# A change to a kernel

A Trainium2 kernel in raw Bass. Each change is traced through the code before it is run; then its result is given, and at the end why.

## The inputs

From the reference program:

~~~python
D_MODEL = 1024
BATCH = 1
SEQ = 256
DEPTH = 1
DEC_BATCH = 8
DEC_SEQ = 16
PAST_LEN = 256
CHUNK = 64
META = 16
HEAD_DIM = 64
MIX_WIDTH = D_MODEL
FOX_WIDTH = MIX_WIDTH // 2
FOX_HEADS = FOX_WIDTH // HEAD_DIM
DIFF_WIDTH = MIX_WIDTH - FOX_WIDTH
DIFF_HEADS = DIFF_WIDTH // (2 * HEAD_DIM)
N_IN = 3 * FOX_WIDTH + FOX_HEADS + 3 * DIFF_WIDTH
SPLITS = [int(i) for i in np.cumsum([FOX_WIDTH, FOX_WIDTH, FOX_WIDTH, FOX_HEADS, DIFF_WIDTH, DIFF_WIDTH, DIFF_WIDTH])[:-1]]
ROPE_THETA = 10000.0
Q_BLOCK = 128
N_EXPERTS = 32
TOP_K = 4
D_FF = D_MODEL
SWIGLU_LIMIT = 7.0
SWIGLU_ALPHA = 1.702
MOE_BLOCK = 128
RMS_EPS = 1e-6
FORGET_BIAS_INIT = 3.0
GAIN_NOISE = 0.01
LAMBDA_STD = 0.1
ROUTER_BIAS_STD = 0.01
BIAS_STD = 0.01
kernel_name = 'fox_diff_hybrid_stream_step'
F32 = jnp.float32
_drawn_inputs = setup_inputs
def setup_inputs(seed: int = 0) -> dict:
    key = jax.random.key(seed)
    ks = iter(jax.random.split(key, 32))
    def normal(shape, scale=1.0):
        return scale * jax.random.normal(next(ks), shape, F32)
    def gain(shape):
        return 1.0 + GAIN_NOISE * normal(shape)
    return {
        'x_prompt': normal((BATCH, SEQ, D_MODEL)),
        'x_sample': normal((DEC_BATCH, DEC_SEQ, D_MODEL)),
        'cache_fox_k': normal((DEPTH, DEC_BATCH, PAST_LEN, FOX_HEADS, HEAD_DIM)),
        'cache_fox_v': normal((DEPTH, DEC_BATCH, PAST_LEN, FOX_HEADS, HEAD_DIM)),
        'cache_fox_logf': jax.nn.log_sigmoid(FORGET_BIAS_INIT + normal((DEPTH, DEC_BATCH, PAST_LEN, FOX_HEADS))),
        'cache_diff_k': normal((DEPTH, DEC_BATCH, PAST_LEN, DIFF_HEADS, 2 * HEAD_DIM)),
        'cache_diff_v': normal((DEPTH, DEC_BATCH, PAST_LEN, DIFF_HEADS, 2 * HEAD_DIM)),
        'meta_tokens': normal((META, D_MODEL)),
        'attn_norm': gain((DEPTH, D_MODEL)),
        'w_in': normal((DEPTH, D_MODEL, N_IN), D_MODEL ** -0.5),
        'b_forget': FORGET_BIAS_INIT + normal((DEPTH, FOX_HEADS), 0.1),
        'fox_q_norm': gain((DEPTH, HEAD_DIM)),
        'fox_k_norm': gain((DEPTH, HEAD_DIM)),
        'diff_q_norm': gain((DEPTH, HEAD_DIM)),
        'diff_k_norm': gain((DEPTH, HEAD_DIM)),
        'lambda_q1': normal((DEPTH, HEAD_DIM), LAMBDA_STD),
        'lambda_k1': normal((DEPTH, HEAD_DIM), LAMBDA_STD),
        'lambda_q2': normal((DEPTH, HEAD_DIM), LAMBDA_STD),
        'lambda_k2': normal((DEPTH, HEAD_DIM), LAMBDA_STD),
        'diff_out_norm': gain((DEPTH, 2 * HEAD_DIM)),
        'w_out': normal((DEPTH, MIX_WIDTH, D_MODEL), MIX_WIDTH ** -0.5),
        'ffn_norm': gain((DEPTH, D_MODEL)),
        'w_router': normal((DEPTH, D_MODEL, N_EXPERTS), D_MODEL ** -0.5),
        'b_router': normal((DEPTH, N_EXPERTS), ROUTER_BIAS_STD),
        'w_gate_up': normal((DEPTH, N_EXPERTS, D_MODEL, 2 * D_FF), D_MODEL ** -0.5),
        'b_gate_up': normal((DEPTH, N_EXPERTS, 2 * D_FF), BIAS_STD),
        'w_down': normal((DEPTH, N_EXPERTS, D_FF, D_MODEL), D_FF ** -0.5),
        'b_down': normal((DEPTH, N_EXPERTS, D_MODEL), BIAS_STD),
    }
def setup_inputs(seed=0):
    import zlib
    import numpy as np
    out = dict(_drawn_inputs(seed))
    spreads = {}
    factors = {'fox_q_norm': 8.0,
     'fox_k_norm': 5.135,
     'diff_k_norm': 3.351,
     'b_gate_up': 8.0,
     'b_down': 8.0}
    for name, (base, spread) in spreads.items():
        noise = np.random.default_rng([zlib.crc32(name.encode()), seed]).standard_normal(out[name].shape)
        drawn = base * np.exp(spread * noise) if base else spread * noise
        out[name] = __import__('jax').numpy.asarray(drawn.astype(out[name].dtype))
    for name, factor in factors.items():
        out[name] = (out[name] * factor).astype(out[name].dtype)
    return out
~~~

## The kernel

This version passes the check below. Parts that the changes do not touch are left out, as marked.

~~~python
import concourse.bass as bass
from concourse import mybir
from contextlib import ExitStack
F32 = mybir.dt.float32
I32 = mybir.dt.int32
U32 = mybir.dt.uint32
ACT = mybir.ActivationFunctionType
ALU = mybir.AluOpType
AX = mybir.AxisListType
D = 1024
META, SEQ, BATCH_D, NEW, PAST = 16, 256, 8, 16, 256
HD = 64
# ... lines 13 to 15 left out
P = 128
# ... lines 17 to 21 left out
NTOK = META + SEQ + P
NKEY_P = META + SEQ
NKEY_S = META + PAST + NEW
SLOTS = 64
PAIRS = E // 2
CHUNKS_OVER = 3 * P // SLOTS - 1
PIECES = 12
RING = 8
SLOT_W = 2048
PIECE_W = 4096
# ... lines 32 to 37 left out
def constants():
# ... lines 39 to 47 left out
    before = ((i[:, None] < i[None, :]) * 1.0).astype(np.float32)
# ... lines 49 to 61 left out
    half = HD // 2
# ... lines 63 to 72 left out
def build(nc, io, out):
    ctx = ExitStack()
    with ctx:
        arena_t = ctx.enter_context(nc.sbuf_tensor("arena", [P, 53200], F32))
        arena = arena_t[:, :]
        psum = ctx.enter_context(nc.psum_tensor("psum", [P, 8 * 512], F32))
        banks = [psum[:, 512 * i:512 * (i + 1)] for i in range(8)]
# ... lines 80 to 83 left out
        def at3(off, a, b):
            return at(off, a * b).rearrange("p (a b) -> p a b", a=a)
# ... lines 86 to 89 left out
        base = RING * PIECE_W
        C = {}
# ... lines 92 to 104 left out
        lf_new = at3(take(64), 8, 8)
        lf = at3(take(32), 4, 8)
# ... lines 107 to 110 left out
        stat = at(take(48), 48)
        xeps = stat[:, 36:40]
        nc0 = take(NKEY_P)
        hnT = at3(take(8 * NTOK), 8, NTOK)
        hn0 = cur - 8 * NTOK
        oT = at3(hn0, 8, 3 * P)
        o_rows = at(hn0 + 8 * 3 * P, P)
        a0 = cur
        qT = [at3(a0, 4, SEQ), at3(a0 + 1024, 4, SEQ)]
        kT = [at3(a0 + 2048, 4, NTOK), at3(a0 + 3648, 4, NTOK)]
        qS = [at(a0 + 5248 + 1024 * g, 1024).rearrange("p (j b c) -> p j b c", j=4, b=8) for g in range(2)]
        V = at(a0 + 7296, 2048).rearrange("p (t g n) -> p t g n", t=2, g=2)
        v3 = [at(a0 + 9344 + 1024 * i, 1024).rearrange("p (g n) -> p g n", g=2) for i in range(2)]
# ... lines 124 to 130 stand in the diff
        pT2 = [at3(5 * PIECE_W + 1632 + 768 * i, 2, 384) for i in range(2)]
        assert a0 + 15328 <= 53200
        t0 = a0 + 11392
        sq = at(t0, 512)
# ... lines 135 to 138 left out
        gains = at3(t0 + 3072, 4, HD)
        lamv = at3(t0 + 3328, 4, HD)
        rot = at(t0 + 3584, 256).rearrange("p (t c h) -> p t c h", t=4, c=2)
        ss8 = at3(t0 + 3840, 2, 8)
# ... lines 143 to 146 left out
        nc_p = at(nc0, NKEY_P)
        w_ff = at3(a0 + 9344, 8, 32)
        ffc = at(a0 + 9600, NTOK)
        ffv, ffl = at3(a0 + 10000, 4, 8), at3(a0 + 10032, 4, 8)
# ... lines 151 to 179 left out
        before, places = C["causal"], C["chunk"][:, 0:SLOTS]
# ... lines 181 to 184 left out
        ident = C["ident"]
# ... lines 186 to 204 left out
        bias_done, bias_kept, chunk_kept = sem("bias_done"), sem("bias_kept"), sem("chunk_kept")
# ... lines 206 to 213 left out
        z_scaled, z_T, zT_copied, ff_done = sem("z_scaled"), sem("z_T"), sem("zT_copied"), sem("ff_done")
        gain_ready, zero_ready, meta_v = sem("gain_ready"), sem("zero_ready"), sem("meta_v")
        lg_v, lg_a, lf_ready, lam_v, lam_a, comb_ready = [sem(n) for n in
            ("lg_v", "lg_a", "lf_ready", "lam_v", "lam_a", "comb_ready")]
        kc_T, kc_v, kc_a, kc_g = sem("kc_T"), sem("kc_v"), sem("kc_a"), sem("kc_g")
        scored, maxed, exped, normed, turned, turn_copied, mixed, mix_copied = [sem(n) for n in
# ... lines 220 to 234 left out
        meta0 = len(units)
        units += [(bi, *BLOCKS[bi][1:], 0) for bi in META_BLOCKS]
        units += [(5, *BLOCKS[5][1:], t) for t in (1, 2, 3)]
        NU = len(units)
        def upto(pred, n):
            return sum(1 for x in units[:n] if pred(x))
        def rows_of(u):
            bi, _, _, t = units[u]
# ... lines 243 to 248 left out
        def is_n(x):
# ... lines 250 to 254 left out
        def free_zo(eng, u, o):
            before = o_before(u, o % 2)
            if before:
                i = before[-1]
                if is_n(units[i]):
                    eng.wait_ge(z_T, upto(is_n, i + 1))
# ... lines 261 to 270 left out
        att = [dict(where="p", g=g, j=j, qt=qt, nk=META + P * (qt + 1))
               for j in range(4) for qt in range(2) for g in range(2)]
        NP = len(att)
        att += [dict(where="s", g=g, b=b, nk=NKEY_S, s=2 * b + g) for b in range(BATCH_D) for g in range(2)]
        NA = len(att)
# ... lines 276 to 286 left out
        def S_pair(i):
            return psum[:, 1024 * (i % 2):1024 * (i % 2 + 1)].rearrange("p (a n) -> p a n", a=2)
# ... lines 289 to 332 left out
        def _(sp):
            sp.dma_start(ident, io["consts"][:, 0:P]).then_inc(s_ident, 16)
# ... lines 335 to 340 left out
            def load_first(k0, arrived):
                c0 = BLOCKS[0][0]
                sp.dma_start(slot(k0 // 4).rearrange("p (k n) -> p k n", k=4),
                             io["w_in"][0, P * k0:P * (k0 + 4), c0:c0 + W].rearrange("(k p) n -> p k n", p=P)
                             ).then_inc(arrived, 16)
# ... lines 346 to 373 left out
            for u, (bi, kind, g, t) in enumerate(units):
# ... lines 375 to 379 left out
                if kind == "k":
                    sp.wait_ge(z_out, upto(is_n, u + 1))
                    sp.dma_start(dst, zo[upto(is_o, u) % 2][rows_of(u)]).then_inc(s_store[upto(is_o, u) % 2], 16)
                elif kind == "v":
                    sp.wait_ge(z_copied, u + 1 - upto(is_n, u + 1))
                    src = V[:, t - 1, g] if t in (1, 2) else zo[upto(is_o, u) % 2][rows_of(u)]
                    which = s_vout if t in (1, 2) else s_store[upto(is_o, u) % 2]
                    sp.dma_start(dst, src).then_inc(which, 16)
# ... lines 388 to 401 left out
                if u == 6:
                    sp.wait_ge(lf_ready, 1)
# ... lines 404 to 418 left out
            for i in range(2):
                sp.wait_ge(s_store[i], 16 * stores_on(NU, i))
# ... lines 421 to 428 left out
            for b in range(2, BATCH_D + 2):
# ... lines 430 to 432 left out
                if b >= 4:
                    sp.wait_ge(mixed, NP + 2 * (b - 4) + 2)
# ... lines 435 to 437 left out
            sp.wait_ge(kc_g, 2 * BATCH_D)
# ... lines 439 to 441 left out
            for s in (3, 5, 4):
                if s == 4:
                    sp.wait_ge(maxed, NA - 1)
                sp.dma_start(piece_slot(s), piece_src(0, s - LEAD)).then_inc(ring_in[s], 16)
            sp.wait_ge(mixed, NA)
# ... lines 447 to 456 left out
            def refill(it, j):
                q = (j + RING) % (2 * PIECES)
                sp.wait_ge(piece_done, it * (2 * PIECES) + (j + 1))
                pair = it * 2 + (2 if j + RING >= 2 * PIECES else 0) + q // PIECES
                s = (q + LEAD) % RING
                sp.dma_start(piece_slot(s), piece_src(pair, q % PIECES)).then_inc(ring_in[s], 16)
# ... lines 463 to 477 left out
            def over(p, r, at_):
                sp.wait_ge(piece_done, at_(PIECES, 0))
                for q in range(PIECES):
                    s, _, use = over_slot(q)
# ... lines 482 to 490 left out
        def _(g_):
# ... lines 492 to 500 left out
            for u, (bi, kind, g, t) in enumerate(units):
# ... lines 502 to 511 left out
                g_.wait_ge(z_scaled, upto(is_n, u + 1))
# ... lines 513 to 518 left out
            g_.wait_ge(zT_copied, upto(is_n, NU))
# ... lines 520 to 524 left out
            for i in range(2):
                g_.wait_ge(s_store[i], 16 * stores_on(NU, i))
            nc.gpsimd.memset(stat[:, 44:45], -0.5)
            def keys(s):
# ... lines 529 to 531 left out
                else:
                    g_.wait_ge(scored, NP + s - 1)
                nc.gpsimd.tensor_copy(kTc[g][:, :, META + PAST:], kT[g][:, :, NKEY_P + NEW * b:NKEY_P + NEW * (b + 1)]
                                      ).then_inc(kc_g, 1)
# ... lines 536 to 564 left out
            def first_two():
                pr = pRK[0][:, 0:2]
                g_.wait_ge(first_table, 1)
                nc.gpsimd.tensor_copy(pr, RK[:, 0:2, 0:2]).then_inc(p_first, 1)
# ... lines 569 to 610 left out
            g_.wait_ge(bias_kept, 4)
# ... lines 612 to 626 left out
        def _(ac):
# ... lines 628 to 640 left out
            def hn_evac(t):
                r0, n = TILES[t]
                ac.wait_ge(xT_done, X_ORDER.index(t) + 1)
                for k in range(4):
                    last = nc.scalar.activation(hnT[:, k, r0:r0 + n], banks[2 * t][:, P * k:P * k + n], ACT.Copy,
                                                scale=gcol[:, k:k + 1])
# ... lines 647 to 664 left out
            def log_gates():
                for f, i in ((ACT.Exp, 1), (ACT.Ln, 2)):
                    ac.wait_ge(lg_v, i)
                    nc.scalar.activation(ffl, ffl, f).then_inc(lg_a, 1)
                    if i == 1:
                        ac.wait_ge(lam_v, 1)
                        nc.scalar.activation(stat[:, 10:12], stat[:, 10:12], ACT.Exp).then_inc(lam_a, 1)
            def zT_evac(u):
                bi, kind, g, t = units[u]
                r0, n = TILES[t]
                m = upto(is_n, u)
                bank = banks[2 + m % 2][:, :].rearrange("p (j r) -> p j r", j=4)
                ac.wait_ge(z_T, m + 1)
                if kind == "k":
                    nc.scalar.activation(kT[g][:, :, r0:r0 + n], bank[:, :, 0:n], ACT.Copy).then_inc(zT_copied, 1)
                elif t < 3:
                    nc.scalar.activation(qT[g][:, :, P * (t - 1):P * t], bank, ACT.Copy).then_inc(zT_copied, 1)
                else:
                    for i in range(2):
                        half = slice(64 * i, 64 * i + 64)
# ... lines 685 to 690 stand in the diff
                n = TILES[t][1]
                rw = rows_of(u)
                z = z_bank(u)[rw, :]
                m = upto(is_n, u)
                ac.wait_ge(z_done, u + 1)
                if kind != "v":
# ... lines 697 to 703 left out
                    late.append(u)
                else:
                    if t in (1, 2):
                        dst = V[:, t - 1, g]
                    else:
                        o = upto(is_o, u)
                        free_zo(ac, u, o)
                        dst = zo[o % 2][rw]
                    nc.scalar.activation(dst, z, ACT.Copy, scale=stat[rw, t:t + 1]).then_inc(z_copied, 1)
# ... lines 713 to 722 stand in the diff
                    log_gates()
            while late:
                zT_evac(late.pop(0))
            def kc_evac(s):
                ac.wait_ge(kc_T, 2 * s + 2)
                if s == 1:
                    for i in range(2):
                        ac.wait_ge(s_store[i], 16 * stores_on(NU, i))
                if s >= 2:
# ... lines 732 to 754 stand in the diff
                if i >= 2:
                    ac.wait_ge(mixed, i - 1)
                tiles = key_tiles(x)
                nf = len(tiles) - 1
                nr = tiles[-1][1]
                if x["where"] == "p" and x["g"] == 0:
# ... lines 761 to 764 left out
                if x["where"] == "p":
                    src, dst = banks[4][:, 0:384], pT2[i % 2][:, 0]
                else:
                    src, dst = banks[2 + i % 2][:, 0:384], pT[i % 2].rearrange("p j r -> p (j r)")
                nc.scalar.activation(dst[:, 0:P * nf], src[:, 0:P * nf], ACT.Copy)
                nc.scalar.activation(dst[0:nr, 2 * P:3 * P], src[0:nr, 2 * P:3 * P], ACT.Copy).then_inc(turn_copied, 1)
            def square_rows(i):
                n = rms_no[i]
                ac.wait_ge(mixed, i + 1)
                if n >= 1:
                    ac.wait_ge(o_sq, n)
                if n >= 2:
# ... lines 777 to 783 stand in the diff
                    exps(i + 2)
                if i == -1:
                    kc_evac(0)
                if NP < i + 3 < NA:
                    kc_evac(i + 3 - NP)
                if NP <= i + 2 < NA:
                    exps(i + 2)
                if NP - 2 <= i < NA:
# ... lines 792 to 794 left out
            def square(t):
                ac.wait_ge(y_added, 2 * t + 2)
                nc.scalar.activation(junk2, y[:, t], ACT.Square, accum_out=stat[:, 20 + t:21 + t]).then_inc(h_sq, 1)
            def square_half(hf):
                ac.wait_ge(y_added, 5 + hf)
                c = (22, 46)[hf]
                nc.scalar.activation(junk2[:, 0:512], y[:, 2, 512 * hf:512 * hf + 512], ACT.Square,
                                     accum_out=stat[:, c:c + 1]).then_inc(h_sq, 1)
            def scale(t):
                ac.wait_ge(h_rc, t + 1)
                nc.scalar.activation(x2n[:, t].rearrange("s (k p) -> s p k", k=8), y[:, t].rearrange("s (p k) -> s p k", k=8),
                                     ACT.Copy, scale=stat[:, 24 + t:25 + t]).then_inc(h_n, 1)
# ... lines 807 to 813 left out
            def gates(t):
                ac.wait_ge(top_done, t + 1)
                nc.scalar.activation(rt[:, 64 + 16 * t:68 + 16 * t], rt[:, 16 * t:16 * t + 4], ACT.Exp,
                                     bias=stat[:, 28 + t:29 + t], accum_out=stat[:, 32 + t:33 + t]).then_inc(gate_done, 1)
# ... lines 818 to 830 left out
            def gathered(at_, u):
                ac.wait_ge(xg_done, at_(2, 1))
                for k in range(4):
                    nc.scalar.activation(XT[u][:, k], banks[6][:, P * k:P * (k + 1)], ACT.Copy,
                                         scale=gcol_x[:, k:k + 1]).then_inc(xg_a, 1)
            def pair(at_, u, next_at=None):
                for n in range(4):
                    ac.wait_ge(glu_ready, at_(4, n + 1))
                    nc.scalar.activation(sg[n % 2], tg[n % 2], ACT.Sigmoid, scale=1.702).then_inc(sig_ready, 1)
                if next_at:
                    gathered(next_at, 1 - u)
                ac.wait_ge(actT_done, at_(2, 1))
                nc.scalar.activation(actT[:, 0:4], banks[4].rearrange("p (c s) -> p c s", c=4), ACT.Copy).then_inc(actT_a, 1)
                ac.wait_ge(selT_done, at_(1, 1))
                nc.scalar.activation(gT, banks[3][:, 0:384], ACT.Copy).then_inc(selT_copied, 1)
                ac.wait_ge(down_done, at_(1, 1))
                nc.scalar.activation(rows[:, 0:512], banks[0], ACT.Copy).then_inc(rows_a, 1)
# ... lines 848 to 858 left out
        def _(ve):
# ... lines 860 to 919 left out
            def gate_logs():
# ... lines 921 to 924 left out
                nc.vector.tensor_tensor(lf, ffv, ffl, ALU.subtract).then_inc(lf_ready, 1)
                ve.wait_ge(lf_ready, 1)
                nc.vector.tensor_copy(lf_new[0:META], lf[0:META, 0:1].to_broadcast([META, 8, 8])).then_inc(lf_ready, 1)
            def gate_sums():
                ve.wait_ge(ncp_done, 1)
                link(nc.vector.tensor_copy(nc_p[0:8], banks[6][0:8, 0:NKEY_P]))
                nc.vector.tensor_copy(nc_p[32:40], nc_p[0:8]).then_inc(lf_ready, 1)
            def keep_bias(p):
# ... lines 933 to 938 left out
                nc.vector.tensor_tensor(T0[p][:, :, META:], B[:, :, META:META + P], causal, ALU.add
                                        ).then_inc(bias_kept, 1)
# ... lines 941 to 989 left out
            ve.wait_ge(bias_kept, 4)
            ve.wait_ge(cum_done, 1)
            nc.vector.tensor_copy(ncs[0:64], banks[7][0:64, 0:NKEY_S]).then_inc(ncs_ready, 1)
            def kc_evac(s):
                ve.wait_ge(kc_T, 2 * s + 1)
                if s == 1:
                    for i in range(2):
                        ve.wait_ge(s_store[i], 16 * stores_on(NU, i))
                if s >= 2:
                    ve.wait_ge(scored, NP + s - 1)
                nc.vector.tensor_copy(kTc[s % 2][:, :, 0:P],
                                      kc_bank(s, 0).rearrange("p (j r) -> p j r", j=4)).then_inc(kc_v, 1)
            def maxes(i):
                x = att[i]
                ve.wait_ge(scored, i + 1)
                c = 12 + 2 * (i % 3)
                if x["where"] == "p":
                    if x["g"] == 1:
                        ve.wait_ge(chunk_kept, 1)
                    if i >= 3:
                        ve.wait_ge(turned, i - 2)
                    for a in range(2):
                        last = nc.vector.tensor_tensor_reduce(
                            out=probs2[i % 3][:, a, 0:x["nk"]], in0=S_pair(i)[:, a, 0:x["nk"]], in1=masked(x, a),
                            scale=-1.0, scalar=3.0e38, op0=ALU.add, op1=ALU.min, accum_out=stat[:, c + a:c + a + 1])
                    last.then_inc(maxed, 1)
                    return
                else:
                    out_, src = stat[:, c:c + 1], banks[i % 2][:, 0:x["nk"]]
                if i >= 3:
                    ve.wait_ge(exped, i - 2)
                if x["g"] == 0:
                    ve.wait_ge(spread, 1)
                    ve.wait_ge(turned, i - 2)
                    nc.vector.tensor_tensor_reduce(out=probs[i % 3][:, 0:x["nk"]], in0=src, in1=TS[:, x["b"]], scale=-1.0,
                                                   scalar=3.0e38, op0=ALU.add, op1=ALU.min, accum_out=out_
                                                   ).then_inc(maxed, 1)
                    return
                nc.vector.tensor_reduce(out_, src, AX.X, ALU.max, negate=True).then_inc(maxed, 1)
            def norms(i):
                x = att[i]
                c = 18 + 2 * (i % 3)
                ve.wait_ge(exped, i + 1)
                if x["where"] == "s":
                    pr = probs[i % 3][:, 0:x["nk"]]
                    link(nc.vector.reciprocal(stat[:, c:c + 1], stat[:, c:c + 1]))
                    nc.vector.tensor_scalar(pr, pr, stat[:, c:c + 1], None, ALU.mult).then_inc(normed, 1)
                    return
                pr = [probs2[i % 3][:, a, 0:x["nk"]] for a in range(2)]
                link(nc.vector.reciprocal(stat[:, c:c + 2], stat[:, c:c + 2]))
                if x["g"] == 0:
                    for a in range(2):
                        last = nc.vector.tensor_scalar(pr[a], pr[a], stat[:, c + a:c + a + 1], None, ALU.mult)
                else:
                    nc.vector.tensor_tensor(stat[:, c + 1:c + 2], stat[:, c + 1:c + 2], stat[:, 11:12], ALU.mult)
                    link(nc.vector.tensor_scalar(pr[0], pr[0], stat[:, c:c + 1], None, ALU.mult))
                    last = nc.vector.scalar_tensor_tensor(out=pr[0], in0=pr[1], scalar=stat[:, c + 1:c + 2], in1=pr[0],
                                                          op0=ALU.mult, op1=ALU.add)
                last.then_inc(normed, 1)
# ... lines 1049 to 1066 left out
            def o_evac(i):
                x = att[i]
                ve.wait_ge(o_turned, rows_no[i] + 1)
                turned_ = banks[6 + i % 2][:, 256:384]
                if x["where"] == "p":
                    nc.vector.tensor_scalar(oT[:, 4 + x["j"], P * x["qt"]:P * (x["qt"] + 1)], turned_,
                                            gcol[:, 16:17], None, ALU.mult).then_inc(mix_copied, 1)
                    return
                cols = slice(SEQ + NEW * x["b"], SEQ + NEW * (x["b"] + 1))
                Ov = turned_.rearrange("p (j i q) -> p j i q", j=4, i=2)
                if x["g"] == 0:
                    for i2 in range(2):
                        half = slice(64 * i2, 64 * i2 + 64)
                        ins = nc.vector.tensor_copy(oT[half, 0:4, cols], Ov[half, :, i2, :])
# ... lines 1081 to 1087 stand in the diff
                    kc_evac(i + 3 - NP)
                if 0 <= i + 2 < NA:
                    maxes(i + 2)
                if i == -1:
# ... lines 1092 to 1098 stand in the diff
                if i - 2 in rows_no:
                    rows_evac(i - 2)
            def residual(n):
                t, hf = n // 2, n % 2
                ve.wait_ge(o_done, n + 1)
                cols = slice(512 * hf, 512 * hf + 512)
# ... lines 1105 to 1179 left out
            def pair(at_, u, next_at=None):
                K = 8
                n0 = [0]
                def lk(ins):
                    n0[0] += 1
                    ins.then_inc(e_step, 1)
                    ve.wait_ge(e_step, at_(K, n0[0]))
                def product(n):
                    ve.wait_ge(sig_ready, at_(4, n + 1))
                    nc.vector.tensor_tensor(act_rows[:, 32 * n:32 * (n + 1)],
                                            ta[n % 2].rearrange("s (p q) -> s p q", q=8),
                                            sg[n % 2].rearrange("s (p q) -> s p q", q=8), ALU.mult
                                            ).then_inc(act_ready, 1)
                for n in range(4):
                    if n < 3:
                        ve.wait_ge(h_done, at_(3, n + 1))
                    else:
                        ve.wait_ge(piece_done, at_(PIECES, 8))
                    H = banks[n]
                    nc.vector.tensor_scalar(tg[n % 2], H[:, 0:512:2], 7.0, None, ALU.min).then_inc(glu_ready, 1)
                    lk(nc.vector.tensor_scalar(tl[n % 2], H[:, 1:512:2], 7.0, -7.0, ALU.min, ALU.max))
                    lk(nc.vector.scalar_tensor_tensor(out=ta[n % 2], in0=tl[n % 2], scalar=1.0, in1=tg[n % 2],
                                                      op0=ALU.add, op1=ALU.mult))
                    if n >= 1:
                        product(n - 1)
                product(3)
                assert n0[0] == K
                if next_at:
                    gathered(next_at, 1 - u)
                ve.wait_ge(actT_done, at_(2, 2))
                nc.vector.tensor_copy(actT[:, 4:8], banks[5].rearrange("p (c s) -> p c s", c=4)).then_inc(actT_v, 1)
                ve.wait_ge(piece_done, at_(PIECES, PIECES))
                nc.vector.tensor_copy(rows[:, 512:1024], banks[1]).then_inc(rows_v, 1)
                for n in range(6):
                    t, hf = n // 2, n % 2
                    cols = slice(512 * hf, 512 * hf + 512)
                    ve.wait_ge(scat_done, at_(6, n + 1))
                    nc.vector.tensor_tensor(y[:, t, cols], banks[4 + n % 2], y[:, t, cols], ALU.add).then_inc(y_added, 1)
# ... lines 1218 to 1232 left out
        def _(pe):
            mm = nc.tensor.matmul
            pe.wait_ge(s_ident, 16)
            pe.wait_ge(s_vec, 48)
            nc.tensor.transpose(banks[0][:, 480:497], vecs[0:17], ident[0:17, 0:17]).then_inc(vec_T, 1)
# ... lines 1238 to 1261 left out
            def gate_cumulate():
                pe.wait_ge(lf_ready, 1)
                R, later = banks[6][0:8], C["cumul"][:, P:P + 1]
                mm(R[:, 0:META], lf[0:META, 0], C["cumul"][0:META, 0:META], start=True, stop=False, skip_group_check=True)
                mm(R[:, META:NKEY_P], lf[0:META, 0], later[0:META].to_broadcast([META, SEQ]), start=True, stop=False,
                   skip_group_check=True)
                mm(R[:, META:META + P], lf[:, 1], C["cumul"][:, 0:P], start=False, stop=False, skip_group_check=True)
                mm(R[:, META + P:NKEY_P], lf[:, 1], later.to_broadcast([P, P]), start=False, stop=False,
                   skip_group_check=True)
                mm(R[:, META + P:NKEY_P], lf[:, 2], C["cumul"][:, 0:P], start=False, stop=True,
                   skip_group_check=True).then_inc(ncp_done, 1)
            def turn_z(u):
                bi, kind, g, t = units[u]
                n = TILES[t][1]
                m = upto(is_n, u)
                pe.wait_ge(z_out, m + 1)
                if m >= 2:
                    pe.wait_ge(zT_copied, m - 1)
                for j in range(4):
                    last = nc.tensor.transpose(banks[2 + m % 2][:, P * j:P * j + n],
                                               zo[upto(is_o, u) % 2][rows_of(u), P * j:P * (j + 1)],
                                               ident[rows_of(u), rows_of(u)])
                last.then_inc(z_T, 1)
            def keep_table(p):
                pe.wait_ge(lf_ready, 3)
                if p >= 1:
                    pe.wait_ge(bias_kept, p)
                for a in range(2):
                    hs = slice(32 * a, 32 * a + 8)
                    last = mm(S_pair(0)[:, a, 0:NKEY_P], ident[hs, 2 * p + 33 * a:2 * p + 33 * a + 1].to_broadcast([8, P]),
                              nc_p[hs, 0:NKEY_P], start=True, stop=True)
                last.then_inc(bias_done, 1)
            def cum_cached():
                pe.wait_ge(z_copied, NU - upto(is_n, NU) - 3)
                pe.wait_ge(z_read, upto(is_n, NU))
# ... lines 1297 to 1299 left out
                mm(R[:, 0:NKEY_S], lf_new[0:META + NEW].rearrange("p b h -> p (b h)"), C["cumul_s"][0:META + NEW, :],
                   start=True, stop=False, skip_group_check=True)
                for t in range(2):
                    w = lf_cache[:, t].rearrange("p b h -> p (b h)")
                    mm(R[:, P * t:P * (t + 1)], w, C["cumul"][:, 0:P], start=False, stop=False, skip_group_check=True)
                    later = C["cumul"][:, P:P + 1]
                    if t == 0:
                        mm(R[:, P:PAST], w, later.to_broadcast([P, P]), start=False, stop=False, skip_group_check=True)
# ... lines 1308 to 1318 stand in the diff
                        for b, block_ in enumerate(META_BLOCKS):
                            wv = slot(2 * block_, 2).rearrange("p (k n) -> p k n", k=8)
                            last = mm(banks[7][32 * b:32 * b + META, :], hnT[:, k, 0:META], wv[:, k],
                                      start=(k == 0), stop=(k == 7))
                            if k == 7:
                                last.then_inc(z_done, 1)
                elif t != 0:
# ... lines 1326 to 1334 left out
                    if len(wide) >= 2:
                        i = wide[-2]
                        if is_n(units[i]):
                            pe.wait_ge(z_read, upto(is_n, i + 1))
                        else:
                            pe.wait_ge(z_copied, i + 1 - upto(is_n, i + 1))
                    wv = slot(2 * bi, 2).rearrange("p (k n) -> p k n", k=8)
# ... lines 1342 to 1347 stand in the diff
                    late.append(u)
                if u in TABLE_AT:
                    keep_table(TABLE_AT[u])
                newest = u - 1 if u < meta0 else -1 if u < meta0 + 4 else meta0 if u < NU - 1 else u
                while late and late[0] <= newest:
                    turn_z(late.pop(0))
# ... lines 1354 to 1358 left out
                    gate_rows()
                if u == 6:
                    gate_cumulate()
# ... lines 1362 to 1368 stand in the diff
                pe.wait_ge(s_ck[b % 2], 32 * (b // 2 + 1))
                if s >= 1:
                    pe.wait_ge(kc_v, s)
                    pe.wait_ge(kc_a, s)
                else:
                    pe.wait_ge(ncs_ready, 1)
                if 1 <= s <= 3:
                    pe.wait_ge(turn_copied, NP - 3 + s)
                for t in range(2):
                    for j in range(4):
# ... lines 1379 to 1409 stand in the diff
                if i == 0:
                    pe.wait_ge(kc_v, 1)
                    pe.wait_ge(kc_a, 1)
                    pe.wait_ge(z_copied, NU - upto(is_n, NU))
                if x["where"] == "p":
                    if NP - 2 <= i:
                        pe.wait_ge(kc_v, i - NP + 4)
                        pe.wait_ge(kc_a, i - NP + 4)
                    if i >= 1:
                        pe.wait_ge(turn_copied, i)
                    for a in range(2 - x["g"]):
                        for c, n, place in key_tiles(x):
                            last = nc.tensor.transpose(banks[4 + a][0:n, P * place:P * (place + 1)],
                                                       probs2[i % 3][:, a, c:c + n], ident)
                    last.then_inc(turned, 1)
                    return
                pe.wait_ge(turn_copied, i - 1)
                pr = probs[i % 3]
                joined = x["g"] == 1
                for c, n, place in key_tiles(x):
                    cols = pr[:, c:c + n]
# ... lines 1431 to 1435 left out
                last.then_inc(turned, 1)
            def mix(i):
# ... lines 1438 to 1443 left out
                if x["where"] == "p":
                    if i == 0:
                        pe.wait_ge(meta_v, 4)
                        pe.wait_ge(z_copied, NU - upto(is_n, NU))
                    v0 = P * x["j"]
                    for n_, (c, n, place) in enumerate(tiles):
                        first, final = n_ == 0, n_ == len(tiles) - 1
                        vr = V[:, place, g] if place < 2 else v3[0][0:META, g]
                        if g == 0:
                            for a in range(2):
                                last = mm(O[64 * a:64 * a + 64, 0:P], vr[:, v0 + 64 * a:v0 + 64 * a + 64],
                                          pT2[i % 2][0:n, a, P * place:P * (place + 1)], start=first, stop=final)
                        else:
                            last = mm(O[:, 0:P], pT2[i % 2][0:n, 0, P * place:P * (place + 1)], vr[:, v0:v0 + P],
                                      start=first, stop=final)
                else:
# ... lines 1460 to 1463 left out
                    for n_, (c, n, place) in enumerate(tiles):
                        for j in range(4):
                            vc = slice(P * j, P * (j + 1))
                            v = cache[b % 2][:, 2 * g + 1, place, vc] if place < 2 else v3[b % 2][0:n, g, vc]
                            last = mm(O[32 * j:32 * j + 32, 0:P], pt[0:n, place, 32 * j:32 * j + 32], v,
                                      start=(n_ == 0), stop=(n_ == len(tiles) - 1))
                last.then_inc(mixed, 1)
# ... lines 1471 to 1476 stand in the diff
                    pe.wait_ge(y_added, n - 1)
                for k in range(8):
                    if k in then:
                        then[k]()
                    wv = slot(k // 2).rearrange("p (k n) -> p k n", k=2)
# ... lines 1482 to 1488 stand in the diff
                    scores(i + 2)
# ... lines 1490 to 1498 stand in the diff
                    pe.wait_ge(mix_copied, copy_no[NP - 1])
                    pe.wait_ge(s_wout, 64)
                    project_out(0)
                if i == NA + 1:
                    project_out(1)
                if i - 2 >= NP:
                    turn_out(i - 2)
            def turn_rows(t, ks=tuple(range(8))):
# ... lines 1507 to 1510 left out
                for k in ks:
                    last = nc.tensor.transpose(turned_row(k), y[:, t, P * k:P * (k + 1)], ident)
# ... lines 1513 to 1522 left out
            def ranks_of_two():
# ... lines 1524 to 1527 left out
                mm(R[:, E:2 * E], before, M[:, 1], start=False, stop=False, skip_group_check=True).then_inc(rank_done, 1)
                for t in range(2):
                    mm(banks[4][:, 0:E], C["ones"], M[:, t], start=(t == 0), stop=False)
            def ranks_of_last():
# ... lines 1532 to 1534 left out
                mm(R[:, 2 * E:3 * E], before, M[:, 2], start=False, stop=True, skip_group_check=True).then_inc(rank_done, 1)
            def totals():
                mm(banks[4][:, 0:E], C["ones"], M[:, 2], start=False, stop=True).then_inc(rank_done, 1)
# ... lines 1538 to 1549 left out
            pe.wait_ge(mix_copied, NA)
# ... lines 1551 to 1565 left out
            def gather(at_, u):
                pe.wait_ge(sel_ready, at_(1, 1))
                for k in range(8):
                    for t in range(3):
                        last = mm(banks[6 + k // 4][:, P * (k % 4):P * (k % 4 + 1)], x2n[:, t, P * k:P * (k + 1)],
# ... lines 1571 to 1577 stand in the diff
                        pe.wait_ge(xg_a, at_(4, 1))
                    if (k, n) == (1, 0):
                        pe.wait_ge(own_ready, at_(1, 1))
                        for n_ in range(4):
                            grp = slice(E * n_, E * (n_ + 1))
                            mm(banks[n_], own_e[u][grp], bgu4[grp], start=False, stop=False, skip_group_check=True)
# ... lines 1584 to 1589 stand in the diff
                        half = slice(SLOTS * x, SLOTS * (x + 1))
                        c0 = 2 * FF * (k % 2) + 512 * n
                        last = mm(banks[n][half], XT[u][:, k, half], piece_slot(s[x])[:, c0:c0 + 512],
                                  start=(k == 0), stop=(k == 7), skip_group_check=True)
# ... lines 1594 to 1596 left out
                        last.then_inc(h_done, 1)
                if next_at:
                    gather(next_at, 1 - u)
                pe.wait_ge(act_ready, at_(4, 2))
# ... lines 1601 to 1606 stand in the diff
                    last = nc.tensor.transpose(banks[4 + c // 4][:, P * (c % 4):P * (c % 4 + 1)],
                                               act[:, P * c:P * (c + 1)], ident)
                    if c % 4 == 3:
                        last.then_inc(actT_done, 1)
                pe.wait_ge(selg_ready, at_(1, 1))
                for t in range(3):
                    last = nc.tensor.transpose(banks[3][:, P * t:P * (t + 1)], selg[u][:, t], ident)
                last.then_inc(selT_done, 1)
                pe.wait_ge(actT_a, at_(1, 1))
                for i in range(2):
                    if i == 1:
                        pe.wait_ge(actT_v, at_(1, 1))
                    s = [arrived(8 + 2 * i + x) for x in range(2)]
                    for hf in range(2):
                        for c in range(4):
                            for x in range(2):
                                half = slice(SLOTS * x, SLOTS * (x + 1))
                                w = piece_slot(s[x])[:, D * c + 512 * hf:D * c + 512 * (hf + 1)]
                                last = mm(banks[hf][half], actT[:, 4 * i + c, half], w, start=False,
                                          stop=(i == 1 and c == 3), skip_group_check=True)
# ... lines 1627 to 1631 left out
                for n in range(6):
# ... lines 1633 to 1635 left out
                    elif n == 1:
# ... lines 1637 to 1639 left out
                    mm(banks[4 + n % 2], gT[:, P * t:P * (t + 1)], rows[:, 512 * hf:512 * hf + 512],
                       start=True, stop=True).then_inc(scat_done, 1)
            def main(it, u, at_, nx):
                def arrived(r):
                    q = PIECES * u + r
# ... lines 1645 to 1651 stand in the diff
                    s, uses, use = over_slot(r)
                    before_ = 16 * PAIRS * PIECES // RING
                    pe.wait_ge(ring_in[s], at_(16 * uses, before_ + 16 * (use + 1) - PAIRS * 16 * uses))
                    return s
                pe.wait_ge(y_added, at_(6, Y_BASE))
                gather(at_, 0)
                pair(at_, 0, arrived)
# ... lines 1659 to 1675 left out
    consts, rot, before = constants()
# ... lines 1677 to 1685 left out
~~~

## The check

Each version is built for the chip and then run in the instruction-level simulator with its race detector on. The run must end, and the outputs must be finite and agree with the reference within bounds. A version can fail by a data race, a semaphore race, a deadlock, NaN or inf, wrong values, a read of memory that it has not written, or a refusal by the build. The simulator fills memory that was never written with NaN and refuses most reads of bytes that still belong to an earlier tile. The race detector takes semaphore waits and drains, with what follows from them, as order. Queue order serves between TensorE's matmuls and transposes, except in the row-tile case below; on another engine it does not order a compute instruction's write after an earlier compute instruction's read, whatever the distance. It also counts as data races, when nothing orders them, two engines on one PSUM bank and 32-partition quadrant, reads included; two matmuls from different row tiles of one tiling mode into one bank and quadrant; and two Pool instructions in which different Q7 cores both read or both write the same 16 partitions, the cores being counted from each operand's start partition. A wait on an engine's compute instruction covers its earlier compute instructions. Most reads of SBUF or PSUM bytes last written under another tensor's name are refused, padding included.

## Change 1, to the kernel above

~~~diff
--- before.py
+++ after.py
@@ -124,7 +124,7 @@
         kTc = [at3(a0 + 11392 + 1152 * g, 4, NKEY_S) for g in range(2)]
         probs = [at(a0 + 13696 + 288 * i, 288) for i in range(3)]
         pT = [at3(a0 + 14560 + 384 * i, 3, 128) for i in range(2)]
-        probs2 = [at3(5 * PIECE_W + 544 * i, 2, NKEY_P) for i in range(3)]
+        probs2 = [at3(4 * PIECE_W + 2304 + 544 * i, 2, NKEY_P) for i in range(3)]
         T1 = [at3(3 * PIECE_W + 544 * p, 2, NKEY_P) for p in range(4)]
         T0 = [at3(3 * PIECE_W + 2176 + 288 * p, 2, META + P) for p in range(4)]
         TD = [at(3 * PIECE_W + 3328, META + P), at(3 * PIECE_W + 3472, NKEY_P)]
@@ -685,6 +685,23 @@
                         last = nc.scalar.activation(qS[g][half, :, :, 16 * i:16 * i + 16],
                                                     bank[half].rearrange("p j (b i) -> p j b i", b=8), ACT.Copy)
                     last.then_inc(zT_copied, 1)
+            def exps(i):
+                x = att[i]
+                ac.wait_ge(maxed, i + 1)
+                if i >= 3:
+                    ac.wait_ge(turned, i - 2)
+                c = 2 * (i % 3)
+                if x["where"] == "p":
+                    for a in range(2):
+                        last = nc.scalar.activation(probs2[i % 3][:, a, 0:x["nk"]], probs2[i % 3][:, a, 0:x["nk"]], ACT.Exp,
+                                                    scale=-1.0, bias=stat[:, 12 + c + a:13 + c + a],
+                                                    accum_out=stat[:, 18 + c + a:19 + c + a])
+                else:
+                    pr = probs[i % 3][:, 0:x["nk"]]
+                    src = pr if x["g"] == 0 else banks[i % 2][:, 0:x["nk"]]
+                    last = nc.scalar.activation(pr, src, ACT.Exp, scale=-1.0 if x["g"] == 0 else 1.0,
+                                                bias=stat[:, 12 + c:13 + c], accum_out=stat[:, 18 + c:19 + c])
+                last.then_inc(exped, 1)
             ac.wait_ge(zero_ready, 2)
             late = []
             for u, (bi, kind, g, t) in enumerate(units):
@@ -713,10 +730,12 @@
                     if t == 0:
                         for i in range(2):
                             nc.scalar.activation(v3[i][0:META, g], z, ACT.Copy, scale=stat[rw, t:t + 1]).then_inc(meta_v, 1)
-                while late and late[0] <= u - 2:
-                    zT_evac(late.pop(0))
                 if u == NU - 3:
                     nc.scalar.activation(stat[:, 40:41], stat[:, 8:9], ACT.Exp)
+                if u == NU - 2:
+                    exps(0)
+                while late and late[0] <= u - 2 and (u >= NU - 2 or late[0] < meta0 + 2):
+                    zT_evac(late.pop(0))
                 if u == 1:
                     meta_rows()
                 if u == LOG_UNIT:
@@ -732,23 +751,6 @@
                     ac.wait_ge(scored, NP + s - 1)
                 nc.scalar.activation(kTc[s % 2][:, :, P:2 * P],
                                      kc_bank(s, 1).rearrange("p (j r) -> p j r", j=4), ACT.Copy).then_inc(kc_a, 1)
-            def exps(i):
-                x = att[i]
-                ac.wait_ge(maxed, i + 1)
-                if i >= 3:
-                    ac.wait_ge(turned, i - 2)
-                c = 2 * (i % 3)
-                if x["where"] == "p":
-                    for a in range(2):
-                        last = nc.scalar.activation(probs2[i % 3][:, a, 0:x["nk"]], probs2[i % 3][:, a, 0:x["nk"]], ACT.Exp,
-                                                    scale=-1.0, bias=stat[:, 12 + c + a:13 + c + a],
-                                                    accum_out=stat[:, 18 + c + a:19 + c + a])
-                else:
-                    pr = probs[i % 3][:, 0:x["nk"]]
-                    src = pr if x["g"] == 0 else banks[i % 2][:, 0:x["nk"]]
-                    last = nc.scalar.activation(pr, src, ACT.Exp, scale=-1.0 if x["g"] == 0 else 1.0,
-                                                bias=stat[:, 12 + c:13 + c], accum_out=stat[:, 18 + c:19 + c])
-                last.then_inc(exped, 1)
             def turn_evac(i):
                 x = att[i]
                 ac.wait_ge(turned, i + 1)
@@ -777,7 +779,7 @@
                     ac.wait_ge(o_ms, n - 1)
                 nc.scalar.activation(osq, banks[6 + i % 2][:, 0:P], ACT.Square,
                                      accum_out=stat[:, n % 2:n % 2 + 1]).then_inc(o_sq, 1)
-            for i in range(-2, NA + 2):
+            for i in range(-1, NA + 2):
                 if 0 <= i < NP - 2:
                     turn_evac(i)
                 if 0 <= i + 2 < NP:
@@ -1081,7 +1083,9 @@
                 else:
                     ins = nc.vector.tensor_scalar(oT[:, 4:8, cols], Ov[:, :, 0, :], gcol[:, 16:17], None, ALU.mult)
                 ins.then_inc(mix_copied, 1)
-            for i in range(-2, NA + 3):
+            maxes(0)
+            norms(0)
+            for i in range(-1, NA + 3):
                 if i - 3 >= NP:
                     o_evac(i - 3)
                 if NP < i + 3 < NA:
@@ -1092,7 +1096,7 @@
                     kc_evac(0)
                 if i - 3 in rows_no and i - 3 < NP:
                     o_evac(i - 3)
-                if 0 <= i + 1 < NA:
+                if 0 < i + 1 < NA:
                     norms(i + 1)
                 if 0 <= i - 1 < NA and not by_rows(i - 1):
                     mix_evac(i - 1)
@@ -1308,11 +1312,38 @@
                     last = mm(R[:, PAST + META:NKEY_S], w, later.to_broadcast([P, NEW]), start=False, stop=(t == 1),
                               skip_group_check=True)
                 last.then_inc(cum_done, 1)
+            def scores(i):
+                x = att[i]
+                if i == 0:
+                    pe.wait_ge(bias_kept, 4)
+                elif NP + 2 > i >= 2:
+                    pe.wait_ge(maxed, i - 1)
+                elif i >= 2:
+                    pe.wait_ge(maxed if x["g"] == 0 else exped, i - 1)
+                nk = x["nk"]
+                g = x["g"]
+                if x["where"] == "p":
+                    q0, j = P * x["qt"], x["j"]
+                    for a in range(2):
+                        half = slice(64 * a, 64 * a + 64)
+                        last = mm(S_pair(i)[:, a, 0:nk], qT[g][half, j, q0:q0 + P], kT[g][half, j, 0:nk],
+                                  start=True, stop=True)
+                else:
+                    b, s = x["b"], x["s"]
+                    S = banks[i % 2]
+                    pe.wait_ge(kc_v, s + 1)
+                    pe.wait_ge(kc_a, s + 1)
+                    pe.wait_ge(kc_g, s + 1)
+                    for j in range(4):
+                        last = mm(S[32 * j:32 * j + 32, 0:nk], qS[g][:, j, b, :], kTc[g][:, j, :], start=True, stop=True)
+                last.then_inc(scored, 1)
             late = []
             for u, (bi, kind, g, t) in enumerate(units):
                 r0, n = TILES[t]
                 if u == NU - 1:
                     cum_cached()
+                    pe.wait_ge(zT_copied, upto(is_n, meta0 + 1))
+                    scores(0)
                 if u == meta0:
                     pe.wait_ge(s_win[5], 16)
                     for k in range(8):
@@ -1342,6 +1373,8 @@
                     for k in range(8):
                         if u == 0 and k == 4:
                             pe.wait_ge(s_win0b, 16)
+                        if u == NU - 1 and k == 4:
+                            turn_z(late.pop(0))
                         last = mm(z_bank(u), hnT[:, k, r0:r0 + n], wv[:, k], start=(k == 0), stop=(k == 7))
                     last.then_inc(z_done, 1)
                 if kind != "v":
@@ -1362,7 +1395,6 @@
             while late:
                 turn_z(late.pop(0))
             pe.wait_ge(zT_copied, upto(is_n, NU))
-            pe.wait_ge(lf_ready, 3)
             pe.wait_ge(comb_ready, 1)
             def turn_cache(s):
                 b, g = s // 2, s % 2
@@ -1379,31 +1411,6 @@
                         last = nc.tensor.transpose(kc_bank(s, t)[:, P * j:P * (j + 1)],
                                                    cache[b % 2][:, 2 * g, t, P * j:P * (j + 1)], ident)
                     last.then_inc(kc_T, 1)
-            def scores(i):
-                x = att[i]
-                if i == 0:
-                    pe.wait_ge(bias_kept, 4)
-                elif NP + 2 > i >= 2:
-                    pe.wait_ge(maxed, i - 1)
-                elif i >= 2:
-                    pe.wait_ge(maxed if x["g"] == 0 else exped, i - 1)
-                nk = x["nk"]
-                g = x["g"]
-                if x["where"] == "p":
-                    q0, j = P * x["qt"], x["j"]
-                    for a in range(2):
-                        half = slice(64 * a, 64 * a + 64)
-                        last = mm(S_pair(i)[:, a, 0:nk], qT[g][half, j, q0:q0 + P], kT[g][half, j, 0:nk],
-                                  start=True, stop=True)
-                else:
-                    b, s = x["b"], x["s"]
-                    S = banks[i % 2]
-                    pe.wait_ge(kc_v, s + 1)
-                    pe.wait_ge(kc_a, s + 1)
-                    pe.wait_ge(kc_g, s + 1)
-                    for j in range(4):
-                        last = mm(S[32 * j:32 * j + 32, 0:nk], qS[g][:, j, b, :], kTc[g][:, j, :], start=True, stop=True)
-                last.then_inc(scored, 1)
             def turn_probs(i):
                 x = att[i]
                 pe.wait_ge(normed, i + 1)
@@ -1471,6 +1478,9 @@
             def turn_out(i):
                 pe.wait_ge(o_copied, rows_no[i] + 1)
                 nc.tensor.transpose(banks[6 + i % 2][:, 256:384], o_rows, ident).then_inc(o_turned, 1)
+            def keep_busy(bank, columns, times=1):
+                for _ in range(times):
+                    mm(bank, ident, arena[:, base:base + columns], start=True, stop=True, skip_group_check=True)
             def project_out(n, then={}):
                 t, hf = n // 2, n % 2
                 if n >= 2:
@@ -1482,7 +1492,8 @@
                     last = mm(banks[4 + n % 2], oT[:, k, P * t:P * (t + 1)], wv[:, k % 2, 512 * hf:512 * hf + 512],
                               start=(k == 0), stop=(k == 7))
                 last.then_inc(o_done, 1)
-            for i in range(-2, NA + 2):
+            spare = banks[5][:, 3 * P:4 * P]
+            for i in range(-1, NA + 2):
                 if NP < i + 3 < NA:
                     turn_cache(i + 3 - NP)
                 if 0 <= i + 2 < NA:
@@ -1490,9 +1501,13 @@
                 if i == -1:
                     turn_cache(0)
                 if i - 3 in rows_no and i - 3 < NP:
+                    if i in (6, 10):
+                        keep_busy(spare, P, 2)
                     turn_out(i - 3)
                 if 0 <= i < NA:
                     turn_probs(i)
+                if i in (4, 8, 12):
+                    keep_busy(spare, P)
                 if 0 <= i - 1 < NA:
                     mix(i - 1)
                 if i == NA:
@@ -1571,7 +1586,7 @@
                                   sel[u][:, t], start=(t == 0), stop=(t == 2))
                     if k % 4 == 3:
                         last.then_inc(xg_done, 1)
-            def pair(at_, u, arrived, next_at=None):
+            def pair(at_, u, arrived, next_at=None, last_one=False):
                 steps = [(k, n) for k in range(6) for n in range(4)] + [(k, n) for n in range(4) for k in (6, 7)]
                 for k, n in steps:
                     if (k, n) == (0, 0):
@@ -1584,6 +1599,8 @@
                         pe.wait_ge(xg_a, at_(4, 4))
                     if (k, n) == (4, 0):
                         pe.wait_ge(xg_v, at_(1, 1))
+                    if (k, n) == (6, 0) and last_one:
+                        keep_busy(banks[7], 512, 2)
                     if k % 2 == 0 and n == 0:
                         s = [arrived(k + x) for x in range(2)]
                     for x in range(2):
@@ -1601,6 +1618,8 @@
                 for hf in range(2):
                     grp = slice(E * hf, E * (hf + 1))
                     mm(banks[hf], own_e[u][grp], bdn2[grp], start=True, stop=False, skip_group_check=True)
+                if last_one:
+                    keep_busy(banks[7], 512)
                 pe.wait_ge(y_added, at_(6, Y_BASE))
                 pe.wait_ge(act_ready, at_(4, 4))
                 for c in range(8):
@@ -1645,7 +1664,7 @@
                     s = (q + LEAD) % RING
                     pe.wait_ge(ring_in[s], it * (16 * 3) + 16 * (q // RING + 1))
                     return s
-                pair(at_, u, arrived, nx)
+                pair(at_, u, arrived, nx, nx is None)
             run_pairs(pe, main)
             def over(p, r_, at_):
                 def arrived(r):
~~~

### Trace

1. The hunks, in order.
   - `probs2` moves from float column 20480 to 4·4096+2304 = 18688.
   - ACT: `exps` is defined earlier. `exps(0)` runs at u = NU-2, and the `late` loop gets a new condition.
   - The ACT loop starts at -1.
   - DVE: `maxes(0)` and `norms(0)` come before a loop from -1, and `norms` in the loop begins at unit 1.
   - PE: `scores` is defined earlier. `scores(0)` follows `cum_cached()` at u = NU-1, behind a `zT_copied` wait.
   - PE: `turn_z` runs inside the k loop of u = NU-1, and the `lf_ready` 3 wait goes.
   - PE: `keep_busy` is new. It writes `spare` = bank 5 columns 384:512 at loop trips 4, 6, 8, 10, 12, and bank 7 in the last expert pair.
   - `last_one` is passed through `pair`.

2. Space of `probs2`. Three buffers of 544 cover 18688 to 20320, inside piece 4 (16384 to 20480). T1, T0 and TD end at 12288+3472+272 = 16032, in piece 3. `pT2` starts at 20480+1632. The definition of TS is left out; eight rows of 288 would take exactly 2304, which fits the offset. The refill of piece 4 waits on `maxed` NA-1, well after the prompt units. No overlap shows.

3. Are block 4's weights finished when `maxes(0)` writes piece 4? DVE first executes `ve.wait_ge(scored, i + 1)`. `scores(0)` sits at u = NU-1, after every block 4 and meta matmul on PE. Unit NU-1 itself reads block 5, in piece 5. That wait covers the earlier PE reads.

4. Can `exps(0)` on ACT at NU-2 deadlock?
   - It needs `maxed` 1, hence `scored` 1, hence `cum_cached()` with all but three v copies, and `zT_copied` through unit meta0.
   - ACT copies the meta v units before NU-2.
   - Unit meta0 is turned by PE at u = meta0+4, and ACT pops it at the end of trip meta0+2. Nothing PE needs up to there comes from a later ACT trip.
   - The last n unit is turned at k == 4 of u = NU-1. The z-bank wait before it names unit meta0+4, whose copy ACT has already made by NU-2.
   
   The chain therefore advances. It assumes that meta0 is the g = 0 key block; META_BLOCKS is left out, though `else meta0` in `newest` agrees with that.

5. Does DVE stall on `norms(0)`? It waits for `exped` 1, which ACT gives at NU-2 once DVE has done `maxes(0)`. DVE then goes on to `maxes(1)` and `kc_evac(0)`. Trip counts agree: unit 0 early, unit 1 at i = -1, each exactly once in `scores`, `maxes` and `exps`; `norms(1)` comes at i = 0.

6. Removed wait `lf_ready` 3: `keep_table` executes it on the same PE queue, and `scores(0)` waits for `bias_kept` 4, which needs those tables. The `comb_ready` wait still precedes `turn_cache`, whose results go over the early buffers. Nothing is lost here.

7. Operands of `keep_busy`: `ident` stationary, moving `arena[:, 32768:32768+columns]`, fp32, at most 512 columns, which is one PSUM bank as the Trainium skill requires. The constants begin at `base`; their layout is left out, so whether all 512 columns are filled cannot be read from the print.

8. `keep_busy(spare, P)` in the unit loop. Which other accesses touch bank 5? For a prompt unit, `turn_probs` writes `banks[4 + a]` for `a in range(2 - x["g"])`, so a g = 0 unit fills banks 4 and 5. `att` is built with g innermost, so even units have g = 0. Units 4, 8 and 12 are all g = 0.

9. Trip 6 first. The `keep_busy(spare, P, 2)` there stands before `turn_probs(6)`. The last user of bank 5 is unit 4. `turn_probs(5)` has already waited `turn_copied` 5, meaning unit 4 is evacuated. Trip 10 is likewise closed by `turn_probs(9)` waiting for `turn_copied` 9.

10. Trip 4 on PE: `scores(6)`, then `turn_probs(4)`, which waits `turn_copied` 4 and transposes unit 4 into banks 4 and 5, bringing `turned` to 5. Next comes `if i in (4, 8, 12): keep_busy(spare, P)`, with no wait, writing all 128 partitions of bank 5. Then `mix(3)` brings `mixed` to 4.

11. On ACT, `turn_evac(4)` starts after `ac.wait_ge(turned, i + 1)`, that is `turned` 5, and `ac.wait_ge(mixed, i - 1)`, that is `mixed` 3. Both increments come from PE instructions before the `keep_busy` matmul. Then the branch `if x["where"] == "p" and x["g"] == 0:` is entered. Its body is left out, but `mix` reads `pT2[i % 2][0:n, a, ...]` for a = 1, the printed copies fill only `pT2[i % 2][:, 0]` from `banks[4]`, and the second half was transposed into bank 5. ACT must read bank 5 there.

12. Does any earlier ACT wait cover the matmul?
    - `exps(5)` in trip 3 waits on `maxed` 6, resting on `scores(5)` from PE trip 3.
    - `square_rows` waits on `mixed` i+1; only a call for unit 3 made before `turn_evac(4)` would cover it. The call line is left out, but the ACT loop runs to NA+1, past the last evacuation at NA-1. That points to a call for unit i-1 or i-2, which puts unit 3 after `turn_evac(4)`.
    
    Nothing printed orders the matmul against the read.

13. Do disjoint columns help? `turn_evac` reads columns below 384 and `spare` is 384:512. The Trainium skill's PSUM page says that two engines on one bank and 32-partition quadrant collide even at disjoint columns, and the check counts that as a data race. Trips 8 and 12 repeat the pattern.

14. The pair's bank 7 matmuls: the first two stand after the `xg_a` 4 and `xg_v` 1 waits for this pair's gather evacuations, at (6, 0). The third comes after the h matmuls and `gather` of the next pair, which `last_one` lacks. Bank 7 looks idle there.

15. Weighing: the early unit 0 chain holds on what is printed, and the constants read is only unverified. The unordered write into bank 5 right after `turn_probs(4)`, against ACT's evacuation of the same bank, is present on every schedule and comes early. The forecast is a PSUM bank data race; the remaining doubt is the left-out branch body and the `square_rows` call.

Verdict before the run: it fails with a data race (chance of passing: 13 in 100).

### Result

The version failed with a data race.

~~~text
PsumBankConflict: PSUM bank conflict (core 0): Activation READ(psum) and the earlier PE WRITE(psum) both use PSUM bank 5, partitions 0-31, and nothing orders them: the earlier instruction is PE instruction #351 and engine Activation is only synchronized with PE instructions through #350.
Prior Instruction I-3834 :  PE Matmult out=[dt.float32@psum_set+2944:[[4096, 128], [1, 128]]] in=[dt.float32@arena_set+32768:[[53200, 128], [1, 128]], dt.float32@arena_set+32768:[[53200, 128], [1, 128]]] start_tensor_calc=True stop_tensor_calc=True tile_size=(128, 128) tile_position=(0, 0) 
Current Instruction I-1373 : ACT Activation wait:S[mixed]>=3 out=[dt.float32@arena_set+22112:[[53200, 128], [384, 2], [1, 128]]] in=[dt.float32@psum_set+2048:[[4096, 128], [512, 2], [1, 128]], 0, 1, 0] func=ActivationFunctionType.Copy 
~~~

## Trying a fix

Step 10 found it, with steps 11 to 13: PE instruction #351 is the `keep_busy(spare, P)` matmul after `turn_probs(4)`, #350 the end of that unit's transposes, and I-1373 is `turn_evac(4)`, waiting for `mixed` 3 and reading bank 5. Trips 8 and 12 share it.

~~~diff
--- before.py
+++ after.py
@@ -1505,8 +1505,8 @@
                         keep_busy(spare, P, 2)
                     turn_out(i - 3)
+                if i in (4, 8, 12):
+                    keep_busy(spare, P)
                 if 0 <= i < NA:
                     turn_probs(i)
-                if i in (4, 8, 12):
-                    keep_busy(spare, P)
                 if 0 <= i - 1 < NA:
                     mix(i - 1)
~~~

Before `turn_probs(4)`, PE has waited for `turn_copied` 3 in `turn_probs(3)`, so unit 2's bank 5 read is over; unit 3 uses bank 4 only. The matmul then precedes the increment to `turned` 5 that ACT awaits. Trips 8 and 12 repeat this, and no count changes. The risk left is a later fault hidden so far: the 512 constant columns read in the last pair, or a left-out user of bank 7. Chance of passing: 86 in 100.

The patched version passed the check.

The run confirms that the fillers of trips 4, 8 and 12 were the fault and that the rest of the change passes this check; the patched version was not run on a chip. The patch cures it: each filler now precedes the increment of `turned` that the evacuation awaits, with no wait added. It gives up filling the gap between `turn_probs` and `mix`. That `turn_copied` 3 means that unit 2's bank 5 read is over rests on four left-out lines of `turn_evac`, where the g = 0 branch stands.

## Why change 1 failed

The rule that decides comes from the check: two engines on one PSUM bank and 32-partition quadrant need an order between them, whatever the columns. A wait covers the PE instructions up to the one that raised the count, not those after it.

Before the change nothing printed wrote bank 5 from PE between the transposes of unit 4, 8 or 12 and the wait for `turn_copied` in `turn_probs` of the next unit, which covers that unit's evacuation. The banks that `turn_cache` uses are left out, but its first call after unit 12 also comes after that wait.

A chip is exposed too: the Trainium skill's PSUM page measures a collision for a TensorE write against a ScalarE access even at disjoint columns, with mostly wrong data read. Not run here.

The trace in hindsight. The forecast was right. Steps 10 and 11 decided it, and both hold. Step 11's bank 5 read was inferred from a left-out branch body; the message prints it, `[512, 2]` from `psum_set+2048`. Step 12 guessed the place of the `square_rows` call; "only synchronized with PE instructions through #350" settles that no earlier wait covered the filler. Step 4 leaned on the left-out META_BLOCKS, step 2 on the left-out TS and step 7 on the constants' layout; the patched version keeps the early unit 0, the moved `probs2` and the bank 7 fillers, so the check accepts those.

To carry over. When filler matmuls are added to a PSUM bank, check that each is ordered against every other engine's access to that bank, either before the semaphore increment that releases the access or after a wait for its end; unused columns of the same bank give no protection.
